# A change to a kernel

A Trainium2 kernel in Tile. Each change is traced through the code before it is run; then its result is given, and at the end why.

## The inputs

From the reference program:

~~~python
D_MODEL = 1024
BATCH = 1
SEQ = 1024
DEPTH = 1
N_MEM = 256
RET_HEADS = 4
RET_DV = D_MODEL // 2 // RET_HEADS
RET_DK = RET_DV // 2
RET_QK_W = RET_HEADS * RET_DK
RET_V_W = RET_HEADS * RET_DV
DIFF_HEADS = 4
DIFF_DH = D_MODEL // 2 // DIFF_HEADS // 2
DIFF_DV = 2 * DIFF_DH
DIFF_QK_W = DIFF_HEADS * 2 * DIFF_DH
DIFF_V_W = DIFF_HEADS * DIFF_DV
MIX_W = RET_V_W + DIFF_V_W
IN_COLS = 2 * RET_QK_W + 2 * RET_V_W + 2 * DIFF_QK_W + DIFF_V_W
XATTN_HEADS = 4
XATTN_DH = D_MODEL // XATTN_HEADS
D_FF = ((8 * D_MODEL // 3 + 127) // 128) * 128
RET_CHUNK = 128
Q_BLOCK = 128
ROPE_BASE = 10000.0
EPS = 1e-6
CHUNK = 64
N_MIXERS = 2
N_POOL_LAYERS = (DEPTH + N_MIXERS - 1) // N_MIXERS
N_GLA_LAYERS = DEPTH // N_MIXERS
POOL_WIDTH = D_MODEL
POOL_WINDOWS = (2, 4, 8, 16)
POOL_GROUPS = len(POOL_WINDOWS)
POOL_GROUP_DIM = POOL_WIDTH // POOL_GROUPS
GLA_HEADS = 4
GLA_KEY_WIDTH = D_MODEL // 2
GLA_VALUE_WIDTH = D_MODEL
GLA_HEAD_K = GLA_KEY_WIDTH // GLA_HEADS
def setup_inputs(seed=0):
    out = dict(first_inputs(seed))
    for name, value in second_inputs(seed + 1).items():
        if name != "x":
            out[name + "_2"] = value
    return out
def setup_inputs(seed=0):
    import zlib
    import numpy as np
    out = dict(_drawn_inputs(seed))
    spreads = {}
    factors = {'ffn1_norm': 4.518,
     'ret_out_norm': 7.858,
     'diff_lq1': 7.277,
     'diff_lk1': 8.0,
     'diff_out_norm': 5.625,
     'xattn_norm': 8.0,
     'mem_norm': 8.0,
     'ffn2_norm': 7.998,
     'norm_w_2': 4.281,
     'pool_group_b_2': 5.313,
     'final_norm_w_2': 7.99,
     'diff_lq2': 8.0,
     'diff_lk2': 8.0}
    for name, (base, spread) in spreads.items():
        noise = np.random.default_rng([zlib.crc32(name.encode()), seed]).standard_normal(out[name].shape)
        drawn = base * np.exp(spread * noise) if base else spread * noise
        out[name] = __import__('jax').numpy.asarray(drawn.astype(out[name].dtype))
    for name, factor in factors.items():
        out[name] = (out[name] * factor).astype(out[name].dtype)
    return out
~~~

## The kernel

This version passes the check below.

~~~python
import math
from contextlib import ExitStack
import numpy as np
import concourse.bass as bass
import concourse.tile as tile
from concourse import mybir
from concourse._compat import with_exitstack
F32 = mybir.dt.float32
F32R = mybir.dt.float32r
I32 = mybir.dt.int32
AF = mybir.ActivationFunctionType
ALU = mybir.AluOpType
AX = mybir.AxisListType.X
P = 128
D = 1024
S = 1024
NK = D // P
MEM0 = 4
X0 = 0
NPRE = 2
XA = 5
H2 = 512
NF = 22
NM = 256
EPS = 1e-6
GAINS = ["ffn1_norm", "mix_norm", "xattn_norm", "mem_norm", "ffn2_norm", "final_norm",
         "norm_w_2", "pool_group_b_2", "pool_scale_2", "final_norm_w_2"]
@with_exitstack
def block_kernel(ctx: ExitStack, tc: tile.TileContext, a: dict, out: bass.AP):
    nc = tc.nc
    V, A, T, G = nc.vector, nc.scalar, nc.tensor, nc.gpsimd
    const = ctx.enter_context(tc.tile_pool(name="const", bufs=1))
    sb = ctx.enter_context(tc.tile_pool(name="sb", bufs=1))
    ps = ctx.enter_context(tc.tile_pool(name="ps", bufs=1, space=bass.MemoryType.PSUM))
    dr = ctx.enter_context(tc.tile_pool(name="dr", bufs=1, space=bass.MemoryType.DRAM))
    cnt = [0]
    def nm(s):
        cnt[0] += 1
        return f"{s}_{cnt[0]}"
    TAGS = {"raw": 2, "A": 4, "B": 4, "g": 5, "acc": 4}
    ROLES = {"raw": "raw", "acc": "acc",
             "m": "A", "u2": "g",
             "g": "g", "hA": "A", "hB": "B",
             "p": "A", "aT": "B", "v": "B", "tab": "B", "tp": "g", "qs": "g", "oh": "acc",
             "xo": "A", "xp": "A", "xq": "B", "kv": "g",
             "pl": "A", "y": "B", "u": "g"}
    def pt(role, shape, dt=F32):
        tag = ROLES.get(role, role)
        return sb.tile([P] + shape, dt, tag=tag, bufs=TAGS[tag], name=nm(role))
    def b4(shape, dt=F32R):
        return sb.tile([P] + shape, dt, tag="b4", bufs=24, name=nm("b4"))
    def nt(shape=[H2], dt=F32):
        return sb.tile([P] + shape, dt, tag="nt", bufs=3, name=nm("nt"))
    def ty(n, dt=F32):
        tag, bufs = ("ty", 24) if n <= 4 else ("tz", 6)
        return sb.tile([P, n], dt, tag=tag, bufs=bufs, name=nm(tag))
    def acc_tile():
        return sb.tile([P, H2], F32, tag="acc", bufs=TAGS["acc"], name=nm("acc"))
    def rs_tile(n=H2):
        return sb.tile([P, n], F32, tag="rs", bufs=2, name=nm("rs"))
    def w4():
        return sb.tile([P, 1024], F32R, tag="w", bufs=10, name=nm("w"))
    def sc2():
        return ps.tile([P, 2, H2], F32, tag="sc", bufs=2, name=nm("sc"))
    def mm1():
        return ps.tile([P, H2], F32, tag="mm", bufs=2, name=nm("mm"))
    def ax1():
        return ps.tile([P, H2], F32, tag="ax", bufs=2, name=nm("ax"))
    def dram(shape, dt=F32):
        n = nm("dr")
        return dr.tile(shape, dt, tag=n, name=n)
    def dma(dst, src):
        dst, src = (t.bitcast(F32) if t.dtype == F32R else t for t in (dst, src))
        nc.sync.dma_start(dst, src)
    def cload(name, shape, pool=const):
        t = pool.tile(shape, F32, tag=name, name=name + "_sb")
        dma(t, a[name])
        return t
    def split(hi, lo, src):
        A.activation(hi, src, AF.Copy)
        V.tensor_tensor(lo, src, hi.bitcast(F32), op=ALU.subtract)
    def load_raw(src, role="raw"):
        r = pt(role, [1024])
        dma(r, src)
        return r
    def load_w(src, r=None):
        if r is None:
            r = load_raw(src)
        hi, lo = w4(), w4()
        split(hi, lo, r)
        return hi, lo
    def wcol(w, c):
        return w[0][:, tsl(c)], w[1][:, tsl(c)]
    PASS = ((0, 0), (0, 1), (1, 0))
    def mm3(o, pairs):
        n = len(pairs)
        for i, (w, x) in enumerate(pairs):
            for j, (p, q) in enumerate(PASS):
                T.matmul(o, w[p], x[q], start=(i == 0 and j == 0), stop=(i == n - 1 and j == 2))
    def rsqrt(v, n):
        i, y, t = ty(n, I32), ty(n), ty(n)
        V.tensor_scalar(i, v.bitcast(I32), 1, None, op0=ALU.arith_shift_right)
        V.tensor_scalar(y.bitcast(I32), i, -1.0, 1597463007.0, op0=ALU.mult, op1=ALU.add)
        for _ in range(3):
            V.scalar_tensor_tensor(t, v, -0.5, y, op0=ALU.mult, op1=ALU.mult)
            V.tensor_tensor(t, t, y, op=ALU.mult)
            V.scalar_tensor_tensor(y, t, 1.5, y, op0=ALU.add, op1=ALU.mult)
        return y
    def sums(acc, n, pin=False):
        o = ax1()
        for j, t in enumerate(acc):
            for i in range(n):
                x = T.matmul(o[:, j * n + i:j * n + i + 1], t[:, tsl(i)], inv, start=True, stop=True)
                if pin:
                    tc.keep_in_program_order(x)
        return o
    def rows(y, n, both=False):
        o = ax1()[:, :n * P]
        for t in range(n):
            tc.keep_in_program_order(T.matmul(o[:, tsl(t)], y[:, t:t + 1].to_broadcast([P, P]), ident, start=True, stop=True))
        r = rs_tile(n * P)
        A.activation(r, o, AF.Copy)
        return (r, o) if both else r
    def weave(a, na, b, nb):
        ia = ib = 0
        while ia < na or ib < nb:
            if ib >= nb or (ia < na and ia * nb <= ib * na):
                next(a, None)
                ia += 1
            else:
                next(b, None)
                ib += 1
        for g in (a, b):
            for _ in g:
                pass
    def sl(h):
        return slice(h * H2, (h + 1) * H2)
    def tsl(t):
        return slice(t * P, (t + 1) * P)
    gains = cload("gains", [P, 80])
    ones = const.tile([P, P], F32, tag="ones", name="ones")
    V.memset(ones, 1.0)
    inv = const.tile([P, 1], F32, tag="inv", name="inv")
    V.memset(inv, 1.0 / D)
    def gcol(name, d):
        c = GAINS.index(name) * 8 + d
        return gains[:, c:c + 1]
    class Norm:
        def __init__(self, gain, first=None):
            self.gain, self.first = gain, first
            self.t = [[None] * NK, [None] * NK]
            self.acc = [[None, None], [None, None]]
            self._rs = [None, None]
            self.rs1 = [None, None]
            self._nat = [None, None]
        def add(self, h, d, x, sq_pool=False):
            t = self.t[h][d] = b4([2, H2])
            g = self.gain(d)
            A.activation(t[:, 0, :], x, AF.Copy, scale=g)
            V.scalar_tensor_tensor(t[:, 1, :], x, g, t[:, 0, :].bitcast(F32), op0=ALU.mult, op1=ALU.subtract)
            q = nt() if d else acc_tile()
            if sq_pool:
                G.tensor_tensor(q, x, x, op=ALU.mult)
            else:
                A.activation(q, x, AF.Square)
            if d == 0:
                self.acc[h][0] = q
            if self.first:
                f = self.first(d)
                if d == 0:
                    acc = self.acc[h][1] = acc_tile()
                    V.tensor_scalar(acc, q, f, None, op0=ALU.mult)
                else:
                    acc = self.acc[h][1]
                    V.scalar_tensor_tensor(acc, q, f, acc, op0=ALU.mult, op1=ALU.add)
            if d:
                G.tensor_tensor(self.acc[h][0], self.acc[h][0], q, op=ALU.add)
        def nat_rs(self, h):
            if self._nat[h] is None:
                o = sums([t for t in self.acc[h] if t is not None], 4)
                n = 8 if self.first else 4
                v = ty(n)
                V.tensor_scalar(v[:, 0:4], o[:, 0:4], EPS, None, op0=ALU.add)
                if self.first:
                    V.scalar_tensor_tensor(v[:, 4:8], v[:, 0:4], EPS, o[:, 4:8], op0=ALU.mult, op1=ALU.add)
                y = rsqrt(v, n)
                z = sb.tile([P, n], F32, tag="rsn", bufs=3, name=nm("rsn"))
                V.tensor_copy(z, y)
                self.rs1[h] = z[:, 0:4]
                self._nat[h] = z[:, n - 4:n]
            return self._nat[h]
        def rs(self, h):
            if self._rs[h] is None:
                self._rs[h] = rows(self.nat_rs(h), 4)
            return self._rs[h]
        def nat(self, tt):
            return self.nat_rs(tt // 4)[:, tt % 4:tt % 4 + 1]
        def x(self, k, h, c=slice(0, H2)):
            t = self.t[h][k]
            return t[:, 0, c], t[:, 1, c]
    def nat_group(src, gi, xs, ntt, evac):
        w = [load_w(src[gi, q]) for q in range(4)]
        for tt in range(ntt):
            o = mm1()
            n = 0
            for k in range(NK):
                x = xs(k, tt)
                for p, q in ((0, 0), (1, 0), (0, 1)):
                    T.matmul(o, x[q], w[k // 2][p][:, (k % 2) * H2:(k % 2 + 1) * H2], start=(n == 0), stop=(n == 23))
                    n += 1
            evac(tt, o)
            yield
    def run(g):
        for _ in g:
            pass
    xT = [[None] * 4 for _ in range(2)]
    def xt(h, d):
        return xT[h][d // 2][:, d % 2, :]
    kT_d = dram([NK, 2, P, NM])
    v_d = dram([2, 2, P, D])
    memT = [b4([4, NM], F32) for _ in range(2)]
    wk_raw, wk0 = {}, (w4(), w4())
    r = pt("raw", [1024])
    mhi, mlo = [pt("m", [4, NM], F32R) for _ in range(2)], [pt("m", [4, NM], F32R) for _ in range(2)]
    for i in range(4):
        if i < 2:
            dma(r[:, sl(i)], a["wk"][0][:, sl(i)])
            split(wk0[0][:, sl(i)], wk0[1][:, sl(i)], r[:, sl(i)])
        dma(memT[i // 2][:, i % 2 * 2:i % 2 * 2 + 2], a["memT"][2 * i:2 * i + 2].rearrange("k p t -> p k t"))
        for k in (2 * i, 2 * i + 1):
            x = memT[k // 4][:, k % 4, :]
            g = gcol("mem_norm", k)
            hi, lo = mhi[k // 4][:, k % 4, :], mlo[k // 4][:, k % 4, :]
            A.activation(hi, x, AF.Copy, scale=g)
            V.scalar_tensor_tensor(lo, x, g, hi.bitcast(F32), op0=ALU.mult, op1=ALU.subtract)
    ident = cload("ident", [P, P])
    for t in range(1, 1 + NPRE):
        wk_raw[t] = load_raw(a["wk"][t], "raw" if t < 2 else "aT")
    def xm(k, c):
        return mhi[k // 4][:, k % 4, c], mlo[k // 4][:, k % 4, c]
    def mem_gen():
        macc = acc_tile()[:, :NM]
        for k in range(NK):
            x = memT[k // 4][:, k % 4, :]
            q = nt([NM]) if k else macc
            G.tensor_tensor(q, x, x, op=ALU.mult)
            if k:
                G.tensor_tensor(macc, macc, q, op=ALU.add)
        def evac(t, o):
            f = pt("u2", [2, NM])
            V.tensor_tensor(f, o.rearrange("p (t m) -> p t m", t=2), mrs.unsqueeze(1).to_broadcast([P, 2, NM]), op=ALU.mult)
            hi, lo = pt("u2", [2, NM], F32R), pt("u2", [2, NM], F32R)
            split(hi, lo, f)
            dma(kT_d[t:t + 2, 0].rearrange("t p m -> p t m"), hi)
            dma(kT_d[t:t + 2, 1].rearrange("t p m -> p t m"), lo)
        prev = None
        for t in range(0, NK, 2):
            o = mm1()
            for i in range(2):
                w = load_w(a["wk"][t + i], wk_raw.get(t + i)) if t + i else wk0
                mm3(o[:, i * NM:(i + 1) * NM], [(wcol(w, k), xm(k, slice(0, NM))) for k in range(NK)])
                if i == 0:
                    if t == 2:
                        o1 = sums([macc], 2, True)
                        mv = ty(2)
                        V.tensor_scalar(mv, o1[:, 0:2], EPS, None, op0=ALU.add)
                        mrn = rsqrt(mv, 2)
                    yield
            if t == 2:
                mrs = rows(mrn, 2)
                evac(*prev)
            if t:
                evac(t, o)
            prev = t, o
            yield
        for g in range(4):
            w = [load_w(a["wv"][g, q]) for q in range(2)]
            hi, lo = pt("u2", [2, NM], F32R), pt("u2", [2, NM], F32R)
            for tt in range(2):
                o = mm1()[:, :NM]
                n = 0
                for k in range(NK):
                    x = xm(k, tsl(tt))
                    for p, q in ((0, 0), (1, 0), (0, 1)):
                        T.matmul(o, x[q], w[k // 4][p][:, (k % 4) * NM:(k % 4 + 1) * NM], start=(n == 0), stop=(n == 23))
                        n += 1
                r = mrn[:, tt:tt + 1]
                A.activation(hi[:, tt, :], o, AF.Copy, scale=r)
                V.scalar_tensor_tensor(lo[:, tt, :], o, r, hi[:, tt, :].bitcast(F32), op0=ALU.mult, op1=ALU.subtract)
            for hl, t in ((0, hi), (1, lo)):
                dma(v_d[:, hl, :, g * NM:(g + 1) * NM].rearrange("t p e -> p t e"), t)
            yield
    mem = mem_gen()
    def ffn(nrm, wg, wu, wd, finish, between=()):
        def gu(fs, hmajor, role):
            w = {}
            hid = {f: [] for f in fs}
            for f, h in [(f, h) for h in range(2) for f in fs] if hmajor else [(f, h) for f in fs for h in range(2)]:
                if f not in w:
                    w[f] = load_w(wg[f]), load_w(wu[f])
                o = sc2()
                nrm.nat_rs(h)
                for j in range(2):
                    mm3(o[:, j, :], [(wcol(w[f][j], k), nrm.x(k, h)) for k in range(NK)])
                g, u = pt("g", [H2]), pt("g", [H2])
                r = nrm.rs(h)
                V.tensor_tensor(g, o[:, 0, :], r, op=ALU.mult)
                A.activation(g, g, AF.Silu)
                V.tensor_tensor(u, o[:, 1, :], r, op=ALU.mult)
                V.tensor_tensor(u, u, g, op=ALU.mult)
                t = pt(role, [2, H2], F32R)
                split(t[:, 0, :], t[:, 1, :], u)
                hid[f].append((t[:, 0, :], t[:, 1, :]))
                if hmajor:
                    for fn in between[len(hid[fs[0]]) + len(hid[fs[1]]) - 1:][:1]:
                        fn()
            return [(load_w(wd[f]), hid[f]) for f in fs]
        def down(blk, last):
            for h in range(2):
                for d in range(NK):
                    o = mm1() if d % 2 else ax1()
                    mm3(o, [(wcol(w, d), hid[h]) for w, hid in blk])
                    V.scalar_tensor_tensor(xt(h, d), o, 0.5, xt(h, d), op0=ALU.mult, op1=ALU.add)
                    if last:
                        finish(h, d)
        prev = None
        for b in range(NF // 2):
            now = gu([2 * b, 2 * b + 1], b == 0, "hA" if b % 2 else "hB")
            if prev is not None:
                down(prev, False)
            prev = now
        down(prev, True)
    def finisher(nrm, spill=None):
        def finish(h, d):
            nrm.add(h, d, xt(h, d))
            if spill is not None:
                dma(spill[d][:, sl(h)], xt(h, d))
        return finish
    def load_xT(h, src, js=range(4)):
        for j in js:
            xT[h][j] = b4([2, H2], F32)
            for e in range(2):
                dma(xT[h][j][:, e, :], src[2 * j + e][:, sl(h)])
    n1 = Norm(lambda d: gcol("ffn1_norm", d))
    def x_in(h, js=range(4)):
        load_xT(h, a["xT"], js)
        for j in js:
            for d in (2 * j, 2 * j + 1):
                n1.add(h, d, xt(h, d), h == 1 and d % 2 == 0)
    def mem_next(n):
        for _ in range(n):
            next(mem, None)
    for i in range(MEM0):
        next(mem)
        if 0 <= i - X0 < 4:
            x_in(0, [i - X0])
    nmix = Norm(lambda d: gcol("mix_norm", d))
    xs1 = [dram([P, S]) for _ in range(NK)]
    ffn(n1, a["w1g"], a["w1u"], a["w1d"], finisher(nmix, xs1),
        (lambda: mem_next(3), lambda: (x_in(1), mem_next(1)), lambda: mem_next(1), lambda: mem_next(9)))
    nxa = Norm(lambda d: gcol("xattn_norm", d))
    cmask = cload("cmask", [P, P])
    dgain = const.tile([P, 4], F32, tag="dgain", name="dgain_sb")
    dma(dgain, a["dgain"])
    V.tensor_scalar(dgain, dgain, 0.8, None, op0=ALU.mult)
    lv = pt("qs", [4, 64])
    for i in range(4):
        dma(lv[:, i, :], a["dlam"][i].partition_broadcast(P))
    lam = const.tile([P, 4], F32, tag="lam", name="lam_sb")
    le = ty(2)
    for i in range(2):
        lp = pt("qs", [64])
        V.tensor_tensor(lp, lv[:, 2 * i, :], lv[:, 2 * i + 1, :], op=ALU.mult)
        V.tensor_reduce(le[:, i:i + 1], lp, axis=AX, op=ALU.add)
    le2 = ty(2)
    A.activation(le2, le, AF.Exp)
    V.tensor_tensor(lam[:, 0:1], le2[:, 1:2], le2[:, 0:1], op=ALU.subtract)
    V.tensor_scalar(lam[:, 1:2], lam[:, 0:1], -0.2, None, op0=ALU.add)
    neglam = lam[:, 1:2]
    def xmix(k, tt):
        return nmix.x(k, tt // 4, tsl(tt % 4))
    dv_d = dram([8, P, H2])
    def evac_dv(tt, o):
        f = pt("tp", [H2])
        A.activation(f, o, AF.Copy, scale=nmix.nat(tt))
        dma(dv_d[tt], f)
    yd_d = [dram([2, P, S]) for _ in range(4)]
    dqk_d = [[dram([2, P, S]) for _ in range(2)] for _ in range(4)]
    def diff_proj(hd):
        w = [load_w(a["win_t"][j * 4 + hd]) for j in range(2)]
        for h in range(2):
            for j in range(2):
                o = mm1()
                nmix.nat_rs(h)
                mm3(o, [(wcol(w[j], k), nmix.x(k, h)) for k in range(NK)])
                f = pt("tp", [H2])
                V.scalar_tensor_tensor(f, o, 0.125 if j == 0 else 1.0, nmix.rs(h), op0=ALU.mult, op1=ALU.mult)
                hi, lo = pt("tp", [H2], F32R), pt("tp", [H2], F32R)
                split(hi, lo, f)
                dma(dqk_d[hd][j][0, :, sl(h)], hi)
                dma(dqk_d[hd][j][1, :, sl(h)], lo)
                yield
    def diff_attn(hd):
        qd, kd = dqk_d[hd]
        def load(h):
            q, k1, k2 = b4([2, H2]), b4([2, H2]), b4([2, H2])
            for t, src in ((k1, (kd, 0, kd, 0)), (q, (qd, 0, qd, 1)), (k2, (kd, 1, kd, 1))):
                for i in range(2):
                    dma(t[i * 64:i * 64 + 64], src[2 * i][src[2 * i + 1], :, sl(h)].rearrange("(c p) t -> p c t", c=2))
            return q, k1, k2
        qk = [load(0), load(1)]
        v = pt("v", [8, P])
        dma(v, dv_d[:, :, tsl(hd)].rearrange("t p e -> p t e"))
        oh, ss = [None] * 2, [None] * 2
        def weights(half, il):
            w = (half * 4 + il + 1) * P
            r = ty(2)
            pr, sm = [], []
            for c in range(2):
                o = sc2().rearrange("p b n -> p (b n)")
                for b in range(half + 1):
                    n = max(min(w - b * H2, H2), 256)
                    for ki in (1, 2):
                        T.matmul(o[:, b * H2:b * H2 + n], qk[half][0][:, c, tsl(il)], qk[b][ki][:, c, :n],
                                 start=(ki == 1), stop=(ki == 2))
                V.tensor_tensor(o[:, w - P:w], o[:, w - P:w], cmask, op=ALU.add)
                m, s = ty(1), ty(1)
                V.tensor_reduce(m, o[:, :w], axis=AX, op=ALU.max, negate=True)
                p = pt("p", [S])
                A.activation(p[:, :w], o[:, :w], AF.Exp, bias=m, accum_out=s)
                V.reciprocal(r[:, c:c + 1], s)
                pr.append(p)
                sm.append(s)
            r1 = ty(1)
            V.tensor_scalar(r1, r[:, 1:2], sm[0], neglam, op0=ALU.mult, op1=ALU.mult)
            V.scalar_tensor_tensor(pr[0][:, :w], pr[1][:, :w], r1, pr[0][:, :w], op0=ALU.mult, op1=ALU.add)
            return pr[0], r
        def turn(half, il, p, r):
            i = half * 4 + il
            aT = pt("aT", [S])
            for j0 in range(0, i + 1, 4):
                nj = min(4, i + 1 - j0)
                o = ax1()
                for j in range(nj):
                    T.transpose(o[:, tsl(j)], p[:, tsl(j0 + j)], ident)
                A.activation(aT[:, j0 * P:(j0 + nj) * P], o[:, :nj * P], AF.Copy)
            return aT, r
        def values(half, il, aT, r):
            i = half * 4 + il
            if il == 0:
                oh[half], ss[half] = pt("oh", [4, P]), ty(4)
            oo = ax1()
            for j in range(i + 1):
                T.matmul(oo[:, :P], aT[:, tsl(j)], v[:, j, :], start=(j == 0), stop=(j == i))
            A.activation(oh[half][:, il, :], oo[:, :P], AF.Copy, scale=r[:, 0:1])
            q = pt("qs", [P])
            A.activation(q, oh[half][:, il, :], AF.Square, accum_out=ss[half][:, il:il + 1])
        def close(half, il):
            if il < 3:
                return
            vv = ty(4)
            V.tensor_scalar(vv, ss[half], 1.0 / P, EPS, op0=ALU.mult, op1=ALU.add)
            y = rsqrt(vv, 4)
            for il in range(4):
                t = oh[half][:, il, :]
                V.tensor_scalar(t, t, y[:, il:il + 1], None, op0=ALU.mult)
        def store(half, il):
            if il < 3:
                return
            o = ax1()
            for il in range(4):
                T.transpose(o[:, tsl(il)], oh[half][:, il, :], ident)
            hi, lo = nt([H2], F32R), nt([H2], F32R)
            A.activation(hi, o, AF.Copy, scale=dgain[:, hd:hd + 1])
            V.scalar_tensor_tensor(lo, o, dgain[:, hd:hd + 1], hi.bitcast(F32), op0=ALU.mult, op1=ALU.subtract)
            dma(yd_d[hd][0, :, sl(half)], hi)
            dma(yd_d[hd][1, :, sl(half)], lo)
        return weights, turn, values, close, store
    qk_d, rv_d = dram([8, P, H2]), dram([8, P, H2])
    def evac_qk(tt, o):
        t = pt("tp", [8, 2, 32])
        A.activation(t.rearrange("p h c d -> p (h c d)"), o, AF.Copy, scale=nmix.nat(tt))
        tab = pt("tab", [2, 8, 2, 32])
        dma(tab, a["rot"][tt])
        u = pt("tp", [8, 2, 32])
        for c in range(2):
            V.tensor_tensor(u[:, :, c, :], t[:, :, 1 - c, :], tab[:, 1, :, c, :], op=ALU.mult)
        V.tensor_tensor(t, t, tab[:, 0], op=ALU.mult)
        V.tensor_tensor(u, u, t, op=ALU.add)
        dma(qk_d[tt], u.rearrange("p h c d -> p (h c d)"))
    def evac_rv(tt, o):
        f = pt("tp", [H2])
        A.activation(f, o, AF.Copy, scale=nmix.nat(tt))
        dma(rv_d[tt], f)
    run(diff_proj(0))
    run(nat_group(a["win_n"], 3, xmix, 8, evac_dv))
    def attn_gen():
        units = [(hd, u) for hd in range(4) for u in range(8)]
        heads, x = {}, {}
        for n in range(len(units) + 4):
            for stage in range(5):
                m = n - stage
                if not 0 <= m < len(units):
                    continue
                hd, u = units[m]
                if hd not in heads:
                    heads[hd] = diff_attn(hd)
                half, il = u // 4, u % 4
                fn = heads[hd][stage]
                if stage == 0:
                    x[m] = fn(half, il)
                elif stage < 3:
                    x[m] = fn(half, il, *x[m])
                else:
                    fn(half, il)
            yield
    def proj_gen():
        yield from diff_proj(1)
        yield from diff_proj(2)
        yield from diff_proj(3)
        yield from nat_group(a["win_n"], 0, xmix, 8, evac_qk)
        yield from nat_group(a["win_n"], 1, xmix, 8, evac_rv)
    weave(attn_gen(), 36, proj_gen(), 28)
    rc = b4([2, H2], F32)
    rmask, rgain = rc[:, 0, :], rc[:, 1, :]
    dma(rgain, a["rgain"].partition_broadcast(P))
    dma(rmask, a["rmask"])
    gch = const.tile([P, 2], F32, tag="gch", name="gch_sb")
    dma(gch, a["gch"])
    qd2 = b4([2, 2, 2, P], F32)
    G.memset(qd2, 0.0)
    yr = [None, None]
    gts = [None] * 4
    def evac_rg(tt, o):
        if tt % 2 == 0:
            gts[tt // 2] = pt(("aT", "v", "tab", "aT")[tt // 2], [2, H2])
        f = gts[tt // 2][:, tt % 2, :]
        A.activation(f, o, AF.Silu, scale=nmix.nat(tt))
        V.tensor_tensor(f, f, rgain, op=ALU.mult)
    def ret_gen():
        qkv, kz, inn, os_ = [None] * 8, [None] * 8, [None] * 8, [None] * 8
        ss, R = [None, None], [None]
        def load(tt):
            qkv[tt] = pt("p", [2, H2])
            dma(qkv[tt][:, 0, :], qk_d[tt])
            dma(qkv[tt][:, 1, :], rv_d[tt])
        def turn(tt):
            o = ax1()
            for j in range(4):
                T.transpose(o[:, tsl(j)], qkv[tt][:, 0, tsl(j)], ident)
            qd = qd2[:, tt % 2]
            ov = o.rearrange("p (j n) -> p j n", n=P)
            V.tensor_copy(qd[0:64, :, 0, :], ov[0:64, 0:2, :])
            V.tensor_copy(qd[64:128, :, 1, :], ov[64:128, 0:2, :])
            kz[tt] = pt("tp", [256])
            A.activation(kz[tt], o[:, 256:512], AF.Copy)
        def inner(tt):
            qd = qd2[:, tt % 2]
            o = ax1()
            for j in range(2):
                T.matmul(o[:, j * 256:(j + 1) * 256], kz[tt][:, tsl(j)], qd[:, j].rearrange("p h n -> p (h n)"), start=True, stop=True)
            inn[tt] = pt("tp", [H2])
            V.tensor_tensor(inn[tt], o, rmask, op=ALU.mult)
        def outer(tt):
            half, tl = tt // 4, tt % 4
            qd = qd2[:, tt % 2]
            if tl == 0:
                ss[half] = ty(16)
            oo = sc2()[:, 0, :]
            for h in range(4):
                T.matmul(oo[:, tsl(h)], inn[tt][:, tsl(h)], qkv[tt][:, 1, tsl(h)], start=True, stop=(tt == 0))
                if tt > 0:
                    T.matmul(oo[:, tsl(h)], qd[:, h // 2, h % 2, :], R[0][:, h // 2, :], start=False, stop=True)
            if tt < 7:
                kv = ax1()
                Rn = pt("tp", [2, P])
                for j in range(2):
                    T.matmul(kv[:, j * 256:(j + 1) * 256], qkv[tt][:, 0, 256 + j * P:256 + (j + 1) * P],
                             qkv[tt][:, 1, j * 256:(j + 1) * 256], start=True, stop=True)
                    for c in range(2):
                        cs = slice(c * 64, c * 64 + 64)
                        src = kv[cs, j * 256 + c * P:j * 256 + (c + 1) * P]
                        if tt == 0:
                            V.tensor_copy(Rn[cs, j, :], src)
                        else:
                            V.scalar_tensor_tensor(Rn[cs, j, :], R[0][cs, j, :], gch[cs, j:j + 1], src, op0=ALU.mult, op1=ALU.add)
                R[0] = Rn
            os_[tt] = acc_tile()
            A.activation(os_[tt], oo, AF.Copy)
            for h in range(4):
                q = pt("qs", [P])
                A.activation(q, os_[tt][:, tsl(h)], AF.Square, accum_out=ss[half][:, tl * 4 + h:tl * 4 + h + 1])
        def close(tt):
            half, tl = tt // 4, tt % 4
            if tl < 3:
                return
            yr[half] = [(b4([2, H2]), b4([2, H2])) for _ in range(2)]
            vv = ty(16)
            V.tensor_scalar(vv, ss[half], 1.0 / P, EPS, op0=ALU.mult, op1=ALU.add)
            y = rsqrt(vv, 16)
            for tt in range(tt - 3, tt + 1):
                for h in range(4):
                    c = (tt % 4) * 4 + h
                    V.scalar_tensor_tensor(os_[tt][:, tsl(h)], os_[tt][:, tsl(h)], y[:, c:c + 1], gts[tt // 2][:, tt % 2, tsl(h)],
                                           op0=ALU.mult, op1=ALU.mult)
        def store(tt):
            half = tt // 4
            for tt in range(tt - 3, tt + 1):
                o = ax1()
                for h in range(4):
                    T.transpose(o[:, tsl(h)], os_[tt][:, tsl(h)], ident)
                for j in range(2):
                    hi, lo = yr[half][j]
                    src = o[:, j * 256:(j + 1) * 256].rearrange("p (h n) -> p h n", n=P)
                    A.activation(hi[:, :, tsl(tt % 4)], src, AF.Copy)
                    V.tensor_tensor(lo[:, :, tsl(tt % 4)], src, hi[:, :, tsl(tt % 4)].bitcast(F32), op=ALU.subtract)
        stages = (load, turn, inner, outer, close)
        for n in range(8 + len(stages) - 1):
            for i in reversed(range(len(stages))):
                if 0 <= n - i < 8:
                    stages[i](n - i)
                    if i == 4 and (n - i) % 4 == 3:
                        yield
                        store(n - i)
            yield
    def proj_add(pieces, xs, h, d, o):
        mm3(o, [(wcol(w, d), x) for w, x in zip(pieces, xs)])
        V.tensor_tensor(xt(h, d), o, xt(h, d), op=ALU.add)
    def yd_load(h):
        yd = []
        for hd in range(4):
            t = b4([2, H2])
            for hl in range(2):
                dma(t[:, hl, :], yd_d[hd][hl, :, sl(h)])
            yd.append((t[:, 0, :], t[:, 1, :]))
        load_xT(h, xs1)
        return yd
    def out_gen():
        yield from nat_group(a["win_n"], 2, xmix, 8, evac_rg)
        w = [load_w(a["wout"][4 + j]) for j in range(4)]
        for h in range(2):
            yd = yd_load(h)
            for d in range(NK):
                proj_add(w, yd, h, d, mm1())
                if d % 2:
                    yield
    weave(ret_gen(), 14, out_gen(), 16)
    fin = finisher(nxa)
    wo_r = [load_w(a["wout"][j]) for j in range(4)]
    for h in range(2):
        for d in range(NK):
            proj_add(wo_r, [(yr[h][j // 2][0][:, j % 2, :], yr[h][j // 2][1][:, j % 2, :]) for j in range(4)],
                     h, d, mm1() if d % 2 else ax1())
            fin(h, d)
    nf2 = Norm(lambda d: gcol("ffn2_norm", d))
    fin2 = finisher(nf2)
    wq, wo, kts, vts, xq, xo = {}, {}, {}, {}, {}, {}
    def xa_q(n):
        hd, h = n // 2, n % 2
        if h == 0:
            wq[hd] = [load_w(a["wq"][2 * hd + j]) for j in range(2)]
        xq[n] = []
        for j in range(2):
            t = pt("xq", [2, H2], F32R)
            o = mm1()
            nxa.nat_rs(h)
            mm3(o, [(wcol(wq[hd][j], k), nxa.x(k, h)) for k in range(NK)])
            f = nt()
            V.scalar_tensor_tensor(f, o, 1.0 / 16, nxa.rs(h), op0=ALU.mult, op1=ALU.mult)
            split(t[:, 0, :], t[:, 1, :], f)
            xq[n].append(t)
            yield
    def xa_attn(n):
        hd, h = n // 2, n % 2
        if h == 0:
            kts[hd], vts[hd] = [], []
            for hl in range(2):
                k = pt("kv", [2, NM], F32R)
                dma(k, kT_d[2 * hd:2 * hd + 2, hl].rearrange("j p m -> p j m"))
                v = pt("kv", [2, NM], F32R)
                dma(v, v_d[:, hl, :, hd * NM:(hd + 1) * NM].rearrange("t p e -> p t e"))
                kts[hd].append(k), vts[hd].append(v)
        kt, vt, q = kts[hd], vts[hd], xq[n]
        pT = [pt("xp", [2, H2], F32R) for _ in range(2)]
        def weights(tp):
            o = sc2()
            m, s, r = ty(2), ty(2), ty(2)
            for e in range(2):
                t = tsl(tp * 2 + e)
                i = 0
                for j in range(2):
                    for x, y in PASS:
                        T.matmul(o[:, 0, e * NM:(e + 1) * NM], q[j][:, x, t], kt[y][:, j, :], start=(i == 0), stop=(i == 5))
                        i += 1
            V.tensor_reduce(m, o[:, 0, :].rearrange("p (e m) -> p e m", e=2), axis=AX, op=ALU.max, negate=True)
            p = nt([2, NM])
            for e in range(2):
                A.activation(p[:, e, :], o[:, 0, e * NM:(e + 1) * NM], AF.Exp, bias=m[:, e:e + 1], accum_out=s[:, e:e + 1])
            V.reciprocal(r, s)
            for e in range(2):
                V.tensor_scalar(p[:, e, :], p[:, e, :], r[:, e:e + 1], None, op0=ALU.mult)
            return p
        def turn(tp, p):
            o = ax1()
            for e in range(2):
                for mt in range(2):
                    T.transpose(o[:, mt * 256 + e * P:mt * 256 + (e + 1) * P], p[:, e, tsl(mt)], ident)
            dst = slice(tp * 256, tp * 256 + 256)
            src = o.rearrange("p (m t) -> p m t", m=2)
            A.activation(pT[0][:, :, dst], src, AF.Copy)
            V.tensor_tensor(pT[1][:, :, dst], src, pT[0][:, :, dst].bitcast(F32), op=ALU.subtract)
        p0 = weights(0)
        yield
        p1 = weights(1)
        yield
        turn(0, p0)
        yield
        turn(1, p1)
        yield
        xo[n] = []
        for j in range(2):
            t = pt("xo", [2, H2], F32R)
            o = ax1()
            mm3(o, [((vt[0][:, mt, tsl(j)], vt[1][:, mt, tsl(j)]), (pT[0][:, mt, :], pT[1][:, mt, :])) for mt in range(2)])
            split(t[:, 0, :], t[:, 1, :], o)
            xo[n].append(t)
        yield
    def xa_o(n, last):
        hd, h = n // 2, n % 2
        if h == 0:
            wo[hd] = [load_w(a["wo"][2 * hd + j]) for j in range(2)]
        for d in range(NK):
            proj_add(wo[hd], [(t[:, 0, :], t[:, 1, :]) for t in xo[n]], h, d, mm1() if last and d % 2 else mm1())
            if last:
                fin2(h, d)
            yield
    run(xa_q(0))
    for n in range(8):
        def fill():
            if n < 7:
                yield from xa_q(n + 1)
            if n > 0:
                yield from xa_o(n - 1, n == 7)
        weave(xa_attn(n), XA, fill(), (2 if n < 7 else 0) + (8 if n else 0))
    run(xa_o(7, True))
    gfg = const.tile([P, 8], F32, tag="gfg", name="gfg_sb")
    V.tensor_tensor(gfg, gains[:, 40:48], gains[:, 48:56], op=ALU.mult)
    gf2 = const.tile([P, 8], F32, tag="gf2", name="gf2_sb")
    V.tensor_tensor(gf2, gains[:, 40:48], gains[:, 40:48], op=ALU.mult)
    npl = Norm(lambda d: gfg[:, d:d + 1], lambda d: gf2[:, d:d + 1])
    xs2 = [dram([P, S]) for _ in range(NK)]
    ffn(nf2, a["w2g"], a["w2u"], a["w2d"], finisher(npl, xs2))
    ptab = cload("ptab", [P, 64])
    yp = [[None] * NK, [None] * NK]
    ysp = [dram([P, 2, H2]) for _ in range(4)]
    def pool_weights(g):
        wg = [load_w(a["pin"][8 + 2 * g + j]) for j in range(2)]
        wu = [load_w(a["pin"][2 * g + j]) for j in range(2)]
        r = pt("raw", [1024])
        dma(r[:, :H2], a["gw"][g].rearrange("p k d -> p (k d)"))
        gw = w4()
        split(gw[:, :H2], gw[:, H2:], r[:, :H2])
        return wg, wu, [gw[:, c].rearrange("p (k d) -> p k d", k=2) for c in (sl(0), sl(1))]
    def pool_in(g, h, wg, wu, carry):
        o = sc2()
        npl.nat_rs(h)
        for j in range(2):
            mm3(o[:, j, :], [(wcol(wg[j], k), npl.x(k, h)) for k in range(NK)])
        rs = npl.rs(h)
        sg = [acc_tile(), acc_tile()]
        for j in range(2):
            V.tensor_tensor(sg[j], o[:, j, :], rs, op=ALU.mult)
            A.activation(sg[j], sg[j], AF.Silu)
        pooled = []
        for j in range(2):
            o = mm1()
            mm3(o, [(wcol(wu[j], k), npl.x(k, h)) for k in range(NK)])
            u = pt("u", [16 + H2])
            if h == 0:
                V.memset(u[:, 0:16], 0.0)
            else:
                V.tensor_copy(u[:, 0:16], carry[j])
            V.tensor_tensor(u[:, 16:], o, rs, op=ALU.mult)
            if h == 0:
                carry[j] = ty(16)
                V.tensor_copy(carry[j], u[:, H2:])
            s = u
            for l in range(g + 1):
                st = 1 << l
                s2 = pt("u", [16 + H2])
                lo = 2 * st - 1
                V.tensor_tensor(s2[:, lo:], s[:, lo:], s[:, lo - st:16 + H2 - st], op=ALU.add)
                s = s2
            pf = pt("u", [H2])
            V.scalar_tensor_tensor(pf, s[:, 16:], 1.0 / (2 << g), u[:, 16:], op0=ALU.mult, op1=ALU.subtract)
            if h == 0:
                V.tensor_tensor(pf[:, 0:16], s[:, 16:32], ptab[:, g * 16:(g + 1) * 16], op=ALU.mult)
                V.tensor_tensor(pf[:, 0:16], pf[:, 0:16], u[:, 16:32], op=ALU.subtract)
            t = pt("pl", [2, H2], F32R)
            split(t[:, 0, :], t[:, 1, :], pf)
            pooled.append((t[:, 0, :], t[:, 1, :]))
        return sg, pooled
    def pool_out(g, h, gw, sg, pooled):
        gh, gl = gw
        for j in range(2):
            ct = 2 * g + j
            o = ax1()
            mm3(o, [((gh[:, kt, tsl(j)], gl[:, kt, tsl(j)]), pooled[kt]) for kt in range(2)])
            V.scalar_tensor_tensor(sg[j], o, gcol("pool_group_b_2", ct), sg[j], op0=ALU.add, op1=ALU.mult)
            sc = gcol("pool_scale_2", ct)
            if ct < 4:
                t = b4([2, H2])
            elif h == 0:
                t = pt("y", [2, H2], F32R)
            else:
                t = pt("pl", [2, H2], F32R)
            A.activation(t[:, 0, :], sg[j], AF.Copy, scale=sc)
            V.scalar_tensor_tensor(t[:, 1, :], sg[j], sc, t[:, 0, :].bitcast(F32), op0=ALU.mult, op1=ALU.subtract)
            if h and ct >= 4:
                dma(ysp[ct - 4], t)
            yp[h][ct] = (t[:, 0, :], t[:, 1, :])
    prev = None
    for g in range(4):
        wg, wu, gw = pool_weights(g)
        carry = [None, None]
        for h in range(2):
            now = (g, h, gw) + pool_in(g, h, wg, wu, carry)
            if prev is not None:
                pool_out(*prev)
            prev = now
    r1, ysq, fw = {}, {}, {}
    def out_init(h):
        load_xT(h, xs2)
        if h:
            for ct in range(4, 8):
                t = b4([2, H2])
                dma(t, ysp[ct - 4])
                yp[1][ct] = (t[:, 0, :], t[:, 1, :])
    def out_proj(h, c0, n, d):
        c = slice(c0, c0 + n)
        if d not in fw:
            fw[d] = load_w(a["pout"][d])
        z = xt(h, d)[:, c]
        o = (mm1() if d % 2 else ax1())[:, :n]
        mm3(o, [(wcol(fw[d], k), (yp[h][k][0][:, c], yp[h][k][1][:, c])) for k in range(NK)])
        if h not in r1:
            r1[h] = rows(npl.rs1[h], 4)
        V.scalar_tensor_tensor(z, z, gcol("final_norm", d), r1[h][:, c], op0=ALU.mult, op1=ALU.mult)
        if c0 + n == H2:
            del fw[d]
        V.tensor_tensor(z, o, z, op=ALU.add)
        q = (nt() if d else acc_tile())[:, :n]
        A.activation(q, z, AF.Square)
        if d in (0, 6, 7):
            ysq[h, c0, d] = q
        else:
            G.tensor_tensor(ysq[h, c0, 0], ysq[h, c0, 0], q, op=ALU.add)
        if d >= 5:
            A.activation(z, z, AF.Copy, scale=gcol("final_norm_w_2", d))
    def out_norm(h, c0, n):
        m = n // P
        o = ax1()
        for i in range(m):
            for d in (0, 6, 7):
                T.matmul(o[:, i:i + 1], ysq[h, c0, d][:, tsl(i)], inv, start=(d == 0), stop=(d == 7))
        v = ty(m)
        V.tensor_scalar(v, o[:, :m], EPS, None, op0=ALU.add)
        return rsqrt(v, m)
    def out_store(h, c0, n, y):
        y = rows(y, n // P, True)
        c = slice(c0, c0 + n)
        for j in (0, 3, 1, 2):
            for d in (2 * j, 2 * j + 1):
                z = xt(h, d)[:, c]
                if d >= 5:
                    G.tensor_tensor(z, z, y[0], op=ALU.mult)
                else:
                    V.scalar_tensor_tensor(z, z, gcol("final_norm_w_2", d), y[1], op0=ALU.mult, op1=ALU.mult)
            cc = slice(h * H2 + c0, h * H2 + c0 + n)
            (nc.sync if j < 2 or not c0 else A).dma_start(out[2 * j:2 * j + 2, :, cc].rearrange("d p s -> p d s"), xT[h][j][:, :, c])
    Q2 = H2 // 2
    out_init(0)
    out_proj(0, 0, H2, 0)
    pool_out(*prev)
    for d in range(1, NK):
        out_proj(0, 0, H2, d)
    out_init(1)
    for d in range(NK + 3):
        if d < NK:
            out_proj(1, 0, Q2, d)
        if d == 1:
            y = out_norm(0, 0, H2)
        if d == 2:
            out_store(0, 0, H2, y)
        if d == NK:
            y = out_norm(1, 0, Q2)
        if d >= 3:
            out_proj(1, Q2, Q2, d - 3)
        if d == NK:
            out_store(1, 0, Q2, y)
    out_store(1, Q2, Q2, out_norm(1, Q2, Q2))
def _tables():
    f = np.float32
    lg = np.log(1.0 - 2.0 ** (-5.0 - np.arange(4, dtype=np.float64)))
    n = np.arange(P)
    inv = 1.0 / (10000.0 ** (np.arange(0, 64, 2, dtype=f) / f(64)))
    ang = (np.arange(S, dtype=f)[:, None] * inv[None, :].astype(f)).astype(f)
    cos, sin = np.cos(ang.astype(np.float64)), np.sin(ang.astype(np.float64))
    rot = np.zeros((8, P, 2, 8, 2, 32))
    for h in range(4):
        qs = np.exp((n + 1.0) * lg[h])
        ks = 0.125 * np.exp((P - 1.0 - n) * lg[h])
        for b, sc in ((0, qs), (1, ks)):
            for t in range(8):
                c, s = cos[t * P:(t + 1) * P], sin[t * P:(t + 1) * P]
                for z in range(2):
                    rot[t, :, 0, b * 4 + h, z] = c * sc[:, None]
                    rot[t, :, 1, b * 4 + h, z] = (s if z else -s) * sc[:, None]
    rmask = np.zeros((P, 4, P))
    gch = np.zeros((P, 2))
    for h in range(4):
        rmask[:, h] = np.where(n[:, None] <= n[None, :], np.exp(-P * lg[h]), 0.0)
        gch[(h % 2) * 64:(h % 2) * 64 + 64, h // 2] = np.exp(P * lg[h])
    cmask = np.where(n[:, None] >= n[None, :], 0.0, -1e30)
    ptab = np.zeros((P, 4, 16))
    for g in range(4):
        ptab[:, g] = 1.0 / np.minimum(np.arange(1, 17), 2 << g)
    return {"rot": rot.reshape(8, P, 2, 8, 2, 32).astype(f), "rmask": rmask.reshape(P, H2).astype(f),
            "gch": gch.astype(f), "cmask": cmask.astype(f), "ptab": ptab.reshape(P, 64).astype(f),
            "ident": np.eye(P, dtype=f)}
def _layout(i):
    c = np.ascontiguousarray
    def cols(w):
        k, n = w.shape
        return c(w.reshape(NK, P, n // P, P).transpose(2, 1, 0, 3)).reshape(n // P, P, 1024)
    def groups(w):
        k, n = w.shape
        return c(w.reshape(4, 2, P, n // H2, H2).transpose(3, 0, 2, 1, 4)).reshape(n // H2, 4, P, 1024)
    def rows(w):
        return c(w.reshape(-1, P, 1024))
    i = {k: np.asarray(v) for k, v in i.items()}
    r = dict(_tables())
    r["gains"] = c(np.concatenate([i[n].reshape(NK, P) for n in GAINS]).T)
    r["memT"] = c(i["mem"][0].T).reshape(NK, P, NM)
    r["xT"] = c(i["x"][0].T).reshape(NK, P, S)
    wkv = i["xattn_wkv"][0]
    r["wk"] = cols(wkv[:, :D])
    r["wv"] = c(wkv[:, D:].reshape(2, 4, P, 4, NM).transpose(3, 0, 2, 1, 4)).reshape(4, 2, P, 1024)
    for j in ("1", "2"):
        r[f"w{j}g"], r[f"w{j}u"] = cols(i[f"ffn{j}_w_gate"][0]), cols(i[f"ffn{j}_w_up"][0])
        r[f"w{j}d"] = rows(i[f"ffn{j}_w_down"][0])
    win = i["w_in"][0]
    r["win_t"] = cols(win[:, 1536:2560])
    r["win_n"] = groups(np.concatenate([win[:, :1536], win[:, 2560:]], axis=1))
    r["rgain"] = c(i["ret_out_norm"].reshape(512))
    r["dgain"] = c(i["diff_out_norm"].reshape(4, P).T)
    r["dlam"] = c(np.concatenate([i["diff_lq1"], i["diff_lk1"], i["diff_lq2"], i["diff_lk2"]]))
    r["wout"], r["wq"], r["wo"] = rows(i["w_out"][0]), cols(i["xattn_wq"][0]), rows(i["xattn_wo"][0])
    r["pin"], r["pout"] = cols(i["pool_in_w_2"][0]), cols(i["pool_out_w_2"][0])
    r["gw"] = c(i["pool_group_w_2"][0].reshape(4, 2, P, 256).transpose(0, 2, 1, 3))
    return r
def kernel(**inputs):
    import concourse.bacc as bacc
    from concourse.bass_utils import run_bass_kernel_spmd
    nc = bacc.Bacc("TRN2", target_bir_lowering=False, num_devices=1)
    arrays, args = {}, {}
    for name, v in _layout(inputs).items():
        arrays[f"in_{name}"] = v
        args[name] = nc.dram_tensor(f"in_{name}", v.shape, mybir.dt.from_np(v.dtype), kind="ExternalInput").ap()
    out = nc.dram_tensor("out_0", (NK, P, S), F32, kind="ExternalOutput").ap()
    with tile.TileContext(nc) as tc:
        block_kernel(tc, args, out)
    r = run_bass_kernel_spmd(nc, [arrays], core_ids=[0])
    return np.ascontiguousarray(r.results[0]["out_0"].reshape(D, S).T).reshape(1, S, D)
~~~

## The check

Each version is built for the chip and then run in the instruction-level simulator with its race detector on. The run must end, and the outputs must be finite and agree with the reference within bounds. A version can fail by a data race, a semaphore race, a deadlock, NaN or inf, wrong values, a read of memory that it has not written, or a refusal by the build. The simulator fills memory that was never written with NaN and refuses most reads of bytes that still belong to an earlier tile. Tile gives a tile its slot at its first write; tiles of one tag take their slots in the order in which the code first writes them, while other ready work may be reordered; a deadlock over slots is found when the kernel is built.

## Change 1, to the kernel above

~~~diff
--- before.py
+++ after.py
@@ -357,7 +357,7 @@
     nmix = Norm(lambda d: gcol("mix_norm", d))
     xs1 = [dram([P, S]) for _ in range(NK)]
     ffn(n1, a["w1g"], a["w1u"], a["w1d"], finisher(nmix, xs1),
-        (lambda: mem_next(3), lambda: (x_in(1), mem_next(1)), lambda: mem_next(1), lambda: mem_next(9)))
+        (lambda: mem_next(2), lambda: (x_in(1), mem_next(1)), lambda: mem_next(1), lambda: mem_next(9)))
     nxa = Norm(lambda d: gcol("xattn_norm", d))
     cmask = cload("cmask", [P, P])
     dgain = const.tile([P, 4], F32, tag="dgain", name="dgain_sb")
~~~

### Trace

1. The diff has one hunk. The first entry of `between` goes from `mem_next(3)` to `mem_next(2)`. No tile, shape, tag size or semaphore changes by name. What moves is the code position of later `mem_gen` pieces, which use tags `w`, `raw`, `g`, `mm` and read `mrs` (tag `rs`), `mrn` (tag `ty`) and `mhi/mlo` (tag `A`).

2. Count of `mem_gen` pieces. The loop `for t in range(0, NK, 2)` yields at `i == 0` and at its end, so 8 pieces; `for g in range(4)` yields 4 more, so 12 in all. `MEM0 = 4` runs pieces 1 to 4. The `between` entries run after the four `hmajor` trips of `gu`, whose index `len(hid[fs[0]]) + len(hid[fs[1]]) - 1` is 0, 1, 2, 3.
   Before: trip 1 runs 5, 6, 7; trip 2 runs `x_in(1)` and 8; trip 3 runs 9; trip 4 runs 10 to 12.
   After: trip 1 runs 5, 6; trip 2 runs `x_in(1)` and 7; trip 3 runs 8; trip 4 runs 9 to 12.

3. Does any piece get lost? The total of calls is 4 + 2 + 1 + 1 + 9 = 17, above 12, and `next(mem, None)` tolerates the surplus. `kT_d` and `v_d` are fully stored. The four `A` tiles of `mhi/mlo` are last read in piece 12, before block `b = 1` asks for `hA`. Closed.

4. Does the half-filled PSUM tile of `t = 6` suffer? It is opened by `mm1()` in piece 7 and finished in piece 8, now with trip 3 in between. Trip 3 uses `sc2()` and, through `sums` and `rows`, `ax1()`; it takes no `mm` slot. Closed for the bank.

5. Tag `w`, 10 slots. After trip 2, f0 and f1 hold 8 tiles and piece 7 takes 2, giving 10. Piece 8 takes 2 after f0's last matmul in trip 3. Pieces 9 to 12, at 4 tiles each, come after f1's last gate/up matmul. Pressure does not rise, so this tag closes.

6. Tag `rs`, `bufs=2`. Its writers, in code order:
   - Piece 4: `mrs = rows(mrn, 2)`, slot one.
   - Trip 1: `r = nrm.rs(h)` with h = 0, slot two. This is cached in `_rs[0]` and read by every later `gu` block.
   - Trip 3: `nrm.rs(1)`, a third tile.
   
   The third tile can only take the slot of `mrs`. Who reads `mrs` last? `evac` for `t = 6`, in piece 8: `V.tensor_tensor(f, o..., mrs.unsqueeze(1)...)`. Formerly piece 8 came in trip 2's callback, before the third tile's code. Now it comes in trip 3's callback, after it.

7. Could reordering rescue this by running piece 8's `evac` ahead of the blocked `A.activation(r, o, AF.Copy)`? Its matmuls go to `mm` and its weights to `w`, so the input `o` might be made ready early. The output is `f = pt("u2", [2, NM])`, and `ROLES` maps `u2` to tag `g`. Trip 3 has already named `g, u = pt("g", [H2]), pt("g", [H2])` in the same tag, and first writes of a tag keep code order. So `f` cannot get its slot before `V.tensor_tensor(g, o[:, 0, :], r, op=ALU.mult)` has its own.

8. The loop of waits is now:
   - trip 3's `g` needs `r`, the `rs(1)` tile;
   - the `rs(1)` tile needs a slot, and `rs(0)` stays live for blocks 1 to 10, so it needs `mrs` released;
   - `mrs` is released after `evac(6)` writes `f`;
   - `f` must follow trip 3's `g` and `u` in tag `g`.
   
   The five slots of `g` do not help, since the block is order rather than space.

9. Did the earlier order avoid it? With piece 8 after trip 2, `f` precedes trip 3's `g` in the tag, `mrs` ends there, and `rs(1)` finds a slot. This agrees with the passing version.

10. Remaining places: `mrn` sits in the 24-slot `ty` and its `rsqrt` is complete in piece 3; b4's count of 24 (8 `xT` plus 16 norm tiles) is unaffected, since `memT` is last read in piece 1. Neither adds a fault. The cycle in step 8 holds on every schedule that keeps the tag order, and it precedes any numeric result. The forecast is a deadlock over slots, found when the kernel is built.

Verdict before the run: it deadlocks (chance of passing: 4 in 100).

### Result

The version deadlocked.

~~~text
DeadlockException: Deadlock detected!
Tile rs_144_765 (needed by I-766, InstActivation from kernel.py::122) is waiting for a slot of tag 'rs' of pool 'sb' (bufs=2); all of that tag's slots are held by rs_52_316, rs_88_448.
Tile w_180_1018 (needed by I-1020, InstActivation from kernel.py::80) is waiting for a slot of tag 'w' of pool 'sb' (bufs=10); all of that tag's slots are held by w_157_872, w_158_873, w_160_878, w_161_879, w_167_942, w_168_943, w_170_948, w_171_949, w_177_1012, w_178_1013.
Tile mm_165_911 (needed by I-912, InstMatmult from kernel.py::285) is waiting for a slot of tag 'mm' of pool 'ps' (bufs=2); all of that tag's slots are held by mm_130_655, mm_164_884.
Tile raw_189_1086 (needed by I-1087, InstDMACopy from kernel.py::74) is waiting for a slot of tag 'raw' of pool 'sb' (bufs=2); all of that tag's slots are held by raw_179_1016, raw_186_1080.
If the tiles on a line above must be live at the same time, raise bufs= for their tag or give some of them another tag.
  line 971, in kernel: with tile.TileContext(nc) as tc:
~~~

## Trying a fix

Steps 6 to 8 found it. `rs_144_765`, needed by I-766, is the `rs(1)` tile of `rows`; `rs_52_316` is `mrs` and `rs_88_448` is `rs(0)`. Piece 8 must therefore precede trip 3, which a second piece in the second callback supplies.

~~~diff
--- before.py
+++ after.py
@@ -358,5 +358,5 @@
     xs1 = [dram([P, S]) for _ in range(NK)]
     ffn(n1, a["w1g"], a["w1u"], a["w1d"], finisher(nmix, xs1),
-        (lambda: mem_next(2), lambda: (x_in(1), mem_next(1)), lambda: mem_next(1), lambda: mem_next(9)))
+        (lambda: mem_next(2), lambda: (x_in(1), mem_next(2)), lambda: mem_next(1), lambda: mem_next(9)))
     nxa = Norm(lambda d: gcol("xattn_norm", d))
     cmask = cload("cmask", [P, P])
~~~

Pieces 7 and 8 now follow `x_in(1)`, so the last reader of `mrs` stands before trip 3's `g`, and `rs(1)` gets its slot. Trips 3 and 4 again run pieces 9 and 10 to 12. The new risk is tag `w`: f0, f1 and piece 7 fill its 10 slots, and piece 8 waits for piece 7's matmuls. These need only `mhi`, `mlo` and a free `mm` slot, so a pass is expected. Chance of passing: 93 in 100.

The patched version passed the check.

The pass confirms that pieces 7 and 8, both ahead of trip 3, cure the fault for the check; it was not run on a chip. The first callback keeps `mem_next(2)`, and piece 7's move past trip 2 stays. "Piece 8 must therefore precede trip 3" is too strong: a third `rs` slot would also break the cycle, space permitting. "These need only `mhi`, `mlo`" leaves out the weights, split from `raw` loads.

## Why change 1 failed

The deciding rule is stated with the check: tiles of one tag are first written in the order in which the code writes them. In tag `g` it holds `evac`'s output behind the third trip's `g`, so a free slot there cannot help. No line of the message names that tag.

Before the change, piece 8 stood in the second trip's callback, so the last read of `mrs` came ahead of `rs(1)` in code order.

On a chip. The build stops while the instructions are being ordered, so no program exists and nothing reaches a chip.

The trace in hindsight. The forecast was right, and by the reported cause; steps 6, 7 and 8 decide the case and hold. The counts hold on recount: 8 + 4 = 12 pieces and 4 + 2 + 1 + 1 + 9 = 17 calls in the failing version, 18 in the patched version. The full `w` and `mm` tags in the message do not contradict steps 4 and 5: they fit a backlog behind the stuck `evac` for `t = 6`. The `g` link rests on the check's rule, and the pass of the patched version, with that `evac` back ahead of the third trip, agrees with it.

To carry over. When generator pieces are shifted between callbacks, list for each small tag the last reader of every live tile and see whether it stays, in code order, ahead of the next tile needing that slot. Where it does not, check that it can still run first: neither its inputs nor the slot of its own output, in the order of that output's tag, may wait for that next tile.
